# A change to a kernel

A Trainium2 kernel in Tile. Each change is traced through the code before it is run; then its result is given, and at the end why.

## The inputs

From the reference program:

~~~python
D_MODEL = 1024
BATCH = 1
SEQ = 2048
DEPTH = 2
DEC_BATCH = 1
DEC_SEQ = 512
PAST_LEN = 128
HEAD_DIM = 64
N_HEADS = D_MODEL // HEAD_DIM
N_KV_HEADS = N_HEADS // 4
GROUP = N_HEADS // N_KV_HEADS
ATTN_WIDTH = N_HEADS * HEAD_DIM
KV_WIDTH = N_KV_HEADS * HEAD_DIM
ATTN_IN_WIDTH = 2 * ATTN_WIDTH + 2 * KV_WIDTH
WINDOW = 128
BLOCK = 128
NUM_BUCKETS = 32
MAX_DISTANCE = 128
N_FGROUPS = 4
FGROUP_CH = D_MODEL // N_FGROUPS
FOURIER_WIDTH = D_MODEL
RMS_EPS = 1e-6
N_MIXERS = 2
N_ATTN_LAYERS = (DEPTH + 1) // 2
N_FOURIER_LAYERS = DEPTH // 2
kernel_name = "hybrid_window_gqa_fnet_encoder"
_drawn_inputs = setup_inputs
def setup_inputs(seed: int = 0) -> dict:
    key = jax.random.key(seed)
    ks = jax.random.split(key, 12)
    f32 = jnp.float32
    return {
        "x_prompt": jax.random.normal(ks[0], (BATCH, SEQ, D_MODEL), f32),
        "x_sample": jax.random.normal(ks[1], (DEC_BATCH, DEC_SEQ, D_MODEL), f32),
        "rel_bias": 0.5 * jax.random.normal(ks[2], (NUM_BUCKETS, N_HEADS), f32),
        "attn_norm": 1.0 + 0.02 * jax.random.normal(ks[3], (N_ATTN_LAYERS, D_MODEL), f32),
        "attn_w_in": jax.random.normal(ks[4], (N_ATTN_LAYERS, D_MODEL, ATTN_IN_WIDTH), f32) * D_MODEL ** -0.5,
        "attn_w_out": jax.random.normal(ks[5], (N_ATTN_LAYERS, ATTN_WIDTH, D_MODEL), f32) * ATTN_WIDTH ** -0.5,
        "attn_sink": 0.5 * jax.random.normal(ks[6], (N_ATTN_LAYERS, N_HEADS), f32),
        "fourier_norm": 1.0 + 0.02 * jax.random.normal(ks[7], (N_FOURIER_LAYERS, D_MODEL), f32),
        "fourier_w_gate": jax.random.normal(ks[8], (N_FOURIER_LAYERS, D_MODEL, FOURIER_WIDTH), f32) * D_MODEL ** -0.5,
        "fourier_w_out": jax.random.normal(ks[9], (N_FOURIER_LAYERS, FOURIER_WIDTH, D_MODEL), f32) * FOURIER_WIDTH ** -0.5,
        "final_norm": 1.0 + 0.02 * jax.random.normal(ks[10], (D_MODEL,), f32),
    }
def setup_inputs(seed=0):
    import zlib
    import numpy as np
    out = dict(_drawn_inputs(seed))
    spreads = {}
    factors = {'attn_norm': 8.0, 'attn_sink': 8.0, 'fourier_norm': 36.032, 'final_norm': 8.532}
    for name, (base, spread) in spreads.items():
        noise = np.random.default_rng([zlib.crc32(name.encode()), seed]).standard_normal(out[name].shape)
        drawn = base * np.exp(spread * noise) if base else spread * noise
        out[name] = __import__('jax').numpy.asarray(drawn.astype(out[name].dtype))
    for name, factor in factors.items():
        out[name] = (out[name] * factor).astype(out[name].dtype)
    return out
~~~

## The kernel

This version passes the check below. Parts that the changes do not touch are left out, as marked.

~~~python
import math
from contextlib import ExitStack
import concourse.bass as bass
from concourse import mybir
from concourse.masks import make_identity
from concourse._compat import with_exitstack
F32 = mybir.dt.float32
F32R = mybir.dt.float32r
BF16 = mybir.dt.bfloat16
I32 = mybir.dt.int32
AF = mybir.ActivationFunctionType
ALU = mybir.AluOpType
PSUM = bass.MemoryType.PSUM
ISSUE = mybir.DependencyInfo(mybir.DependencyClass.NoSync, mybir.DependencyReason.DATA)
DRAM = bass.MemoryType.DRAM
P = 128
D = 1024
SEQ = 2048
DEC = 512
T = SEQ + DEC
KD = D // P
NH = 16
HD = 64
EPS = 1e-6
WARM = 12
LAG = 3
AVLAG = 2
BIG = 1.0e30
CH = 512
CHUNKS = [(2048, SEQ, T), (0, 0, SEQ), (512, 0, SEQ), (1024, 0, SEQ), (1536, 0, SEQ)]
def f32(ap):
    return ap.bitcast(F32)
# ... lines 33 to 35 left out
):
    nc = tc.nc
    PE, ACT, DVE, POOL, SP = nc.tensor, nc.scalar, nc.vector, nc.gpsimd, nc.sync
    cpool = ctx.enter_context(tc.tile_pool(name="cpool", bufs=1))
    main = ctx.enter_context(tc.tile_pool(name="main", bufs=1))
    wstack = ctx.enter_context(ExitStack())
    wp = wstack.enter_context(tc.tile_pool(name="wp", bufs=1, side="right"))
    dram = ctx.enter_context(tc.tile_pool(name="dram", bufs=1, space=DRAM))
    psum = ctx.enter_context(tc.tile_pool(name="psum", bufs=6, space=PSUM))
    ident = cpool.tile([P, P], F32, name="ident")
    make_identity(nc, ident)
    ones = cpool.tile([P, P], F32, name="ones")
    DVE.memset(ones, 1.0)
    mhalf = cpool.tile([P, 8], F32, name="mhalf")
    POOL.memset(mhalf, -0.5)
    g0s = cpool.tile([P, KD], F32, name="g0s")
    SP.dma_start(g0s, g0.rearrange("(k p) -> p k", p=P))
    x1d = dram.tile([T, D], F32, name="x1d")
    s2d = [dram.tile([n, D], F32, name=f"s2d{i}") for i, n in enumerate((SEQ, DEC))]
    odd = dram.tile([4, 2, P, D], F32, name="odd")
    gsd = dram.tile([4, P, D], F32, name="gsd")
    def bank(name):
        return psum.tile([P, 512], F32, tag="bank", name=name)
    def inv_rms(ss, n, name):
        inv = main.tile([P, 8], F32, tag="inv", bufs=2, name=name)
        DVE.tensor_scalar(inv[:, :n], ss[:, :n], 1.0 / D, EPS, ALU.mult, ALU.add)
        POOL.tensor_tensor(inv[:, :n], inv[:, :n], mhalf[:, :n], ALU.pow)
        return inv
    def matmul3(out, a, b, start, stop, w=None):
        PE.matmul(out, a[0], b[0], start=start, stop=False)
        PE.matmul(out, a[0], b[1], start=False, stop=False)
        PE.matmul(out, a[1], b[0], start=False, stop=stop)
    def load_w(src, name, lo_engine=None):
        w32 = main.tile([P, D], F32, tag="w32", bufs=2, name=f"w32{name}")
        SP.dma_start(w32, src)
        hi = wp.tile([P, D], F32R, tag="whi", bufs=3, name=f"whi{name}")
        lo = wp.tile([P, D], F32R, tag="wlo", bufs=3, name=f"wlo{name}")
        ACT.copy(hi, w32)
        (lo_engine or POOL).tensor_tensor(lo, w32, f32(hi), ALU.subtract)
        return hi, lo
    def after(ins, anchor):
        if anchor is not None:
            tc.add_manual_dep(ins.ins, anchor.ins.name, ISSUE, reason="issue order")
    def attention_phase():
        with ExitStack() as es:
            ap = es.enter_context(tc.tile_pool(name="attn", bufs=1))
            spsum = es.enter_context(tc.tile_pool(name="spsum", bufs=1, space=PSUM))
            def stats(c):
                tok, lo_t, hi_t = CHUNKS[c]
                nt = min(640, hi_t - tok) // P
                ss = main.tile([P, 8], F32, tag="ss", bufs=2, name=f"ss{c}")
                def one(i):
                    xt = ap.tile([P, D], F32, tag="x", bufs=3, name=f"xs{c}_{i}")
                    SP.dma_start(xt, x[tok + i * P : tok + (i + 1) * P, :])
                    junk = main.tile([P, D], BF16, tag="junk", bufs=1, name=f"jk{c}_{i}")
                    sq = ACT.activation(junk, xt, AF.Square, accum_out=ss[:, i : i + 1])
                    after(sq, last_exp[0])
                return [lambda i=i: one(i) for i in range(nt)] + [lambda: inv_rms(ss, nt, f"inv{c}")]
            def spread(c, inv):
                tok, lo_t, hi_t = CHUNKS[c]
                nt = min(640, hi_t - tok) // P
                invb = ap.tile([P, 640], F32, tag="invb", name=f"invb{c}")
                for i0 in range(0, nt, 4):
                    m = min(4, nt - i0)
                    ps = bank(f"ib{c}_{i0}")
                    dg = ap.tile([P, 4, P], F32, tag="tmp", bufs=2, name=f"dg{c}_{i0}")
# ... lines 102 to 108 left out
            def make_h(c, invb):
# ... lines 110 to 112 left out
                for k in range(KD):
                    if invb is None:
                        if k % 2 == 0:
                            xk2 = wp.tile([P, 2, CH], F32, tag="uT", bufs=8, name=f"xk{c}_{k}")
                        xk = xk2[:, k % 2]
                    else:
                        xk = ap.tile([P, 640], F32, tag="xk", bufs=2, name=f"xk{c}_{k}")
# ... lines 120 to 122 left out
                    h = main.tile([P, 2, CH], F32R, tag="hT", bufs=8, name=f"h{c}_{k}")
# ... lines 124 to 127 left out
                    if n > CH:
                        if k % 4 == 0:
                            hl = wp.tile([P, 4, 2, P], F32R, tag="uT", bufs=8, name=f"hl{c}_{k}")
# ... lines 131 to 136 left out
            idle = ap.tile([P, 512], BF16, tag="s", bufs=2, name="idle")
# ... lines 138 to 144 left out
            def bias_rows():
                rowd = dram.tile([NH, 512], F32, name="rowd")
                rb = ap.tile([33, NH], F32, tag="rb", name="rb")
                DVE.memset(rb[32:33], 1.0)
                SP.dma_start(rb[:32], rel_bias)
                oh = ap.tile([33, 512], F32, tag="s", bufs=2, name="oh")
# ... lines 151 to 153 left out
                brow = ap.tile([NH, 512], F32, tag="tmp", bufs=2, name="brow")
                DVE.tensor_copy(brow, bp[:NH])
                SP.dma_start(rowd, brow)
                sk = ap.tile([P, NH], F32, tag="sk", name="sk")
# ... lines 158 to 161 left out
            for i in range(2):
                s = spsum.tile([P, 512], F32, name=f"spt{i}")
                DVE.memset(s, 0.0)
                spt.append(s)
            kwin = [ap.tile([P, 2, 768], F32R, name=f"kwin{g}") for g in range(4)]
# ... lines 167 to 169 left out
            def scaled(ps, invb, name):
                if invb is None:
                    return ps
                t = ap.tile([P, CH], F32, tag="tmp", bufs=2, name=f"sc{name}")
                DVE.tensor_tensor(t, ps, invb[:, :CH], ALU.mult)
                return t
            def kv_proj(c, hs, halo, norms=None, early=None):
# ... lines 177 to 184 left out
                def evac_k(t, ps, n, wc):
                    ps = scaled(ps, invb, f"k{t}")
                    for j in range(2):
                        kw = kwin[2 * t + j]
                        sp = ps[j * 64 : j * 64 + 64, :n]
                        cs = slice(wc, wc + n)
                        ACT.copy(kw[0:64, 0, cs], sp)
                        DVE.tensor_copy(kw[64:128, 0, cs], sp)
                        DVE.tensor_tensor(kw[0:64, 1, cs], sp, f32(kw[0:64, 0, cs]), ALU.subtract)
                        DVE.tensor_tensor(kw[64:128, 1, cs], sp, f32(kw[64:128, 0, cs]), ALU.subtract)
                wk = early or [load_w(w_in[8 + t], f"k{c}_{t}", DVE) for t in range(2)]
                def wslice(w, k, c0, n):
                    hi, lo = w[k // 4]
                    ks = slice((k % 4) * 256 + c0, (k % 4) * 256 + c0 + n)
                    return hi[:, ks], lo[:, ks]
                def cols(h, c0, n):
                    return h[0][:, c0 : c0 + n], h[1][:, c0 : c0 + n]
# ... lines 202 to 205 left out
                if halo:
# ... lines 207 to 209 left out
                    kh = ap.tile([P, 256], F32, tag="tmp", bufs=2, name=f"kh{c}")
# ... lines 211 to 222 left out
                for i0 in range(0, len(blocks), 4):
# ... lines 224 to 228 left out
                    for i, (src, c0, b) in enumerate(group):
                        v = ap.tile([P, 4, 2, HD], F32R, tag="v", bufs=6, name=f"v{c}_{b}")
                        vp = ps[i].rearrange("p (g d) -> p g d", g=4)
                        sc = 0.5
                        if inv is not None:
                            sc = ap.tile([P, 1], F32, tag="vsc", bufs=2, name=f"vsc{c}_{b}")
# ... lines 235 to 248 left out
            def qg_proj(c, p, hs, res, invb=None):
                steps = []
                st = {}
                def load():
                    st["q"] = load_w(w_in[p], f"q{c}_{p}", None if p else DVE)
                    st["g"] = load_w(w_in[12 + p], f"g{c}_{p}", None if p else DVE)
                def mm(which, k):
                    if k == 0:
                        st["ps" + which] = bank(f"{which}p{c}_{p}")
                    ks = slice(k * P, (k + 1) * P)
                    w = st[which]
                    matmul3(st["ps" + which], (w[0][:, ks], w[1][:, ks]), hs[k], k == 0, k == KD - 1)
                def evac_q():
                    ps = scaled(st["psq"], invb, f"q{p}")
                    qa = ap.tile([P, CH], F32R, tag="qa", bufs=2, name=f"qa{c}_{p}")
                    qb = ap.tile([P, CH], F32R, tag="qb", bufs=2, name=f"qb{c}_{p}")
                    ACT.activation(qa[0:64], ps[0:64], AF.Copy, scale=-0.125)
                    DVE.scalar_tensor_tensor(qa[64:128], ps[0:64], -0.125, f32(qa[0:64]), ALU.mult, ALU.subtract)
                    ACT.activation(qb[64:128], ps[64:128], AF.Copy, scale=-0.125)
                    DVE.scalar_tensor_tensor(qb[0:64], ps[64:128], -0.125, f32(qb[64:128]), ALU.mult, ALU.subtract)
                    res["q"] = (qa, qb)
                def evac_g():
                    ps = scaled(st["psg"], invb, f"g{p}")
                    th = ap.tile([P, CH], F32, tag="tmp", bufs=2, name=f"th{c}_{p}")
                    ACT.activation(th, ps, AF.Tanh, scale=0.5)
                    s = ap.tile([P, CH], F32, tag="s", bufs=2, name=f"s{c}_{p}")
                    DVE.scalar_tensor_tensor(s, th, 1.0, ps, ALU.add, ALU.mult)
                    res["s"] = s
                steps.append(load)
                for k in range(KD):
                    steps.append(lambda k=k: mm("q", k))
                steps.append(evac_q)
                for k in range(KD):
                    steps.append(lambda k=k: mm("g", k))
                steps.append(evac_g)
                return steps
            def attention(c, p, res, uTs):
# ... lines 286 to 288 left out
                def start():
                    bt = ap.tile([P, 2, 386], F32, tag="bias", bufs=2, name=f"b{c}_{p}")
                    SP.dma_start(
                        bt[:, :, 1:385],
                        bass.AP(rowd.tensor, rowd.offset + p * 1024, [[1, P], [512, 2], [1, 384]]),
                    )
                    DVE.tensor_copy(bt[:, :, 0], sk[:, 2 * p : 2 * p + 2])
                    DVE.tensor_copy(bt[:, :, 385], sk[:, 2 * p : 2 * p + 2])
                    st["bias"] = bt
                    uT = wp.tile([P, 2, CH], F32R, tag="uT", bufs=8, name=f"uT{c}_{p}")
                    uTs.append((uT[:, 0], uT[:, 1]))
                    st["uT"] = uT
                def span(b):
                    gb = tok // P + b
                    k0 = 1 if tok + b * P == lo_t else 0
                    k1 = 2 if tok + (b + 1) * P == hi_t else 3
                    return gb, k0, k1
                def scores(b, j):
# ... lines 307 to 310 left out
                    for part in range(2):
# ... lines 312 to 317 left out
                        )
                    e0, e1 = (1 + k0 * P, 386) if k1 == 3 else (0, 1 + k1 * P)
                    n = e1 - e0
                    s = ap.tile([P, 386], F32, tag="S", bufs=LAG + 2, name=f"S{c}_{p}_{b}_{j}")
                    mn = ap.tile([P, 1], F32, tag="mn", bufs=LAG + 2, name=f"mn{c}_{p}_{b}_{j}")
                    DVE.tensor_tensor_reduce(
                        out=s[:, e0:e1], in0=ps[:, 1 + e0 : 1 + e1], in1=st["bias"][:, j, 386 - e1 : 386 - e0][:, ::-1],
                        scale=1.0, scalar=3.0e38, op0=ALU.add, op1=ALU.min, accum_out=mn,
                    )
                    den = ap.tile([P, 1], F32, tag="den", bufs=LAG + 2, name=f"den{c}_{p}_{b}_{j}")
                    last_exp[0] = ACT.activation(
                        s[:, e0:e1], s[:, e0:e1], AF.Exp, bias=mn, scale=-1.0, accum_out=den
                    )
                    DVE.reciprocal(den, den)
                    ks = slice(1 + k0 * P, 1 + k1 * P)
                    DVE.tensor_scalar(s[:, ks], s[:, ks], den, None, ALU.mult)
                    st[b, j] = s
                def transp(b, j):
                    gb, k0, k1 = span(b)
                    s = st.pop((b, j))
                    if j == 0:
                        st["pt", b] = (
                            ap.tile([P, 3, 2, P], F32R, tag="pth", bufs=2, name=f"pth{c}_{p}_{b}"),
                            ap.tile([P, 3, 2, P], F32R, tag="ptl", bufs=2, name=f"ptl{c}_{p}_{b}"),
                        )
                    hi, lo = st["pt", b]
                    ps = bank(f"pt{c}_{p}_{b}_{j}").rearrange("p (k q) -> p k q", q=P)
                    for kb in range(k0, k1):
                        PE.transpose(ps[:, kb, :], s[:, 1 + kb * P : 1 + (kb + 1) * P], ident)
                    ACT.copy(hi[:, k0:k1, j, :], ps[:, k0:k1, :])
                    DVE.tensor_tensor(lo[:, k0:k1, j, :], ps[:, k0:k1, :], f32(hi[:, k0:k1, j, :]), ALU.subtract)
                def av(b):
                    gb, k0, k1 = span(b)
                    hi, lo = st.pop(("pt", b))
                    if b % 2 == 0:
                        st["av"] = bank(f"av{c}_{p}_{b}")
                    out = st["av"][:, (b % 2) * 256 : (b % 2) * 256 + 256]
                    for kb in range(k0, k1):
                        v = vblk[gb - 1 + kb][:, g].rearrange("p a d -> p (a d)")
                        for part, pt in enumerate((hi, lo)):
                            PE.matmul(
                                out, v, pt[:, kb].rearrange("p h q -> p (h q)"),
                                start=kb == k0 and part == 0, stop=kb == k1 - 1 and part == 1,
                            )
                def out_evac(b):
                    ps = st["av"].rearrange("p (b h q) -> p b h q", b=2, h=2)
                    t2 = ap.tile([64, 2, 2, P], F32, tag="t2", bufs=1, name=f"t2{c}_{p}_{b}")
                    last_evac[0] = ACT.copy(t2, ps[64:128])
                    o = ap.tile([P, 2, P], F32, tag="o", bufs=2, name=f"o{c}_{p}_{b}")
                    for j in range(2):
                        DVE.tensor_tensor(o[64 * j : 64 * j + 64], ps[0:64, :, j], t2[:, :, j], ALU.add)
                    cs = slice((b - 1) * P, (b + 1) * P)
                    of = o.rearrange("p b q -> p (b q)")
                    eng = DVE if p == 7 and b == 3 else POOL
                    eng.tensor_tensor(of, of, res["s"][:, cs], ALU.mult)
                    uT = st["uT"]
                    ACT.copy(uT[:, 0, cs], of)
                    eng.tensor_tensor(uT[:, 1, cs], of, f32(uT[:, 0, cs]), ALU.subtract)
                return start, scores, transp, av, out_evac
            def out_proj(c, uTs):
# ... lines 378 to 380 left out
                def mm(half, k):
                    if k == 0:
                        st["ps"] = [bank(f"op{c}_{half}_{i}") for i in range(4)]
                    if k % 2 == 0:
                        st["w"] = load_w(w_out[half, k // 2], f"o{c}_{half}_{k}")
                    hi, lo = st["w"]
                    ws = slice((k % 2) * 512, (k % 2) * 512 + 512)
                    for i in range(4):
                        cs = slice(i * P, (i + 1) * P)
                        a = (uTs[k][0][:, cs], uTs[k][1][:, cs])
                        matmul3(st["ps"][i], a, (hi[:, ws], lo[:, ws]), k == 0, k == KD - 1)
                def evac(half):
                    for i in range(4):
                        rows = slice(tok + i * P, tok + (i + 1) * P)
                        cols = slice(half * 512, half * 512 + 512)
                        xt = main.tile([P, 512], F32, tag="xr", bufs=3, name=f"xr{c}_{half}_{i}")
                        SP.dma_start(xt, x[rows, cols])
                        DVE.tensor_tensor(xt, xt, st["ps"][i], ALU.add)
                        SP.dma_start(x1d[rows, cols], xt)
                for half in range(2):
                    for k in range(KD):
                        steps.append(lambda half=half, k=k: mm(half, k))
                    steps.append(lambda half=half: evac(half))
                return steps
            HB = [(b, j) for b in range(4) for j in range(2)]
            tail = []
            bias = []
            def first_norms():
                bias.extend(bias_rows())
                return [s() for s in stats(0)][-1]
            for c in range(len(CHUNKS)):
                if c:
                    hs, halo = make_h(c, invb)
                for s in tail:
                    s()
                if c:
                    invb0 = kv_proj(c, hs, halo)
                else:
                    invb0 = kv_proj(c, hs, halo, first_norms, early)
                rowd, sk = bias
                uTs = []
                res = [{} for p in range(8)]
                at = [attention(c, p, res[p], uTs) for p in range(8)]
                for s in qg_proj(c, 0, hs, res[0], invb0):
                    s()
                at[0][0]()
                fill = []
                for i in range(64 + LAG + AVLAG):
                    p, n = divmod(i, 8)
                    if n == 0 and i < 64:
                        if p < 7:
                            at[p + 1][0]()
                            fill = qg_proj(c, p + 1, hs, res[p + 1], invb0)
                        else:
                            op = out_proj(c, uTs)
                            fill, rest, tail = op[:4], op[4:7], op[7:]
                    if c + 1 < len(CHUNKS):
                        if i == 24:
                            norm_steps = stats(c + 1)
                        if i >= 28 and i % 4 == 0 and norm_steps:
                            inv = norm_steps.pop(0)()
                        elif i == 56:
                            invb = spread(c + 1, inv)
                    if i < 64:
                        at[p][1](*HB[n])
# ... lines 446 to 448 left out
                    if i < 64:
                        m = len(fill) * (n + 1) // 8 - len(fill) * n // 8
                        todo = fill[len(fill) * n // 8 :][:m]
                        for s in todo[: m // 2]:
                            s()
                    k -= AVLAG
                    if 0 <= k < 64 and k % 2 == 1:
                        b = k % 8 // 2
                        at[k // 8][3](b)
                        if b % 2 == 1:
                            at[k // 8][4](b)
                    if i < 64:
                        for s in todo[m // 2 :]:
                            s()
                    elif rest:
                        rest.pop(0)()
            return tail
    def fourier_phase(tail):
        with ExitStack() as es:
            fp = es.enter_context(tc.tile_pool(name="four", bufs=1, reuse_waits="tile"))
            psum2 = es.enter_context(tc.tile_pool(name="psum2", bufs=2, space=PSUM, reuse_waits="tile"))
            gb = fp.tile([P, D], F32, tag="gb", bufs=1, name="g1b")
            SP.dma_start(gb, bass.AP(g1.tensor, g1.offset, [[0, P], [1, D]]))
            ch = fp.tile([P, 2, 2, 256], F32R, tag="tab", bufs=2, name="chan_sb")
            POOL.dma_start(ch, chan)
            mir = fp.tile([P, 8], I32, name="mir")
            SP.dma_start(mir, mirror)
            def zt(name):
                return zp.tile([P, D], F32, tag="Z", bufs=14, name=name)
            def load_res(w, name, stage):
                res, steps = [], []
                def load(half, k2):
                    w32 = stage(f"w32{name}{half}_{k2}")
                    SP.dma_start(w32, w[half, k2])
                    for kk in range(2):
                        t = fp.tile([P, 2, 512], F32R, tag="wres", bufs=16, name=f"wr{name}{half}_{k2}_{kk}")
                        src = w32[:, kk * 512 : kk * 512 + 512]
                        ACT.copy(t[:, 0], src)
                        DVE.tensor_tensor(t[:, 1], src, f32(t[:, 0]), ALU.subtract)
                        res.append((t[:, 0], t[:, 1]))
                for half in range(2):
                    for k2 in range(4):
                        steps.append(lambda half=half, k2=k2: load(half, k2))
                return res, steps
            def split_T(src, name, flip=False):
                out = []
                for hf in range(2):
                    ps = bank(f"tr{name}_{hf}")
                    for k in range(4):
                        c0 = (hf * 4 + k) * P
                        PE.transpose(ps[:, k * P : (k + 1) * P], src[:, c0 : c0 + P], ident)
                    t = main.tile([P, 2, 512], F32R, tag="hT", bufs=8, name=f"tT{name}_{hf}")
                    src4 = ps.rearrange("p (k q) -> p k q", k=4)
                    if flip:
                        src4 = src4[:, :, ::-1]
                    hi, lo = (t[:, i].rearrange("p (k q) -> p k q", k=4) for i in range(2))
                    ACT.copy(hi, src4)
                    DVE.tensor_tensor(lo, src4, f32(hi), ALU.subtract)
                    for k in range(4):
                        out.append((t[:, 0, k * P : (k + 1) * P], t[:, 1, k * P : (k + 1) * P]))
                return out
            def sumsq(src, name):
                ss = main.tile([P, 8], F32, tag="ss", bufs=2, name=f"ss{name}")
                junk = main.tile([P, D], BF16, tag="junk", bufs=1, name=f"jk{name}")
                ACT.activation(junk, src, AF.Square, accum_out=ss[:, 0:1])
                return inv_rms(ss, 1, f"inv{name}")
            def norm_T(t):
                xt = fp.tile([P, D], F32, tag="x", bufs=3, name=f"x1_{t}")
                SP.dma_start(xt, x1d[t * P : (t + 1) * P, :])
                inv = sumsq(xt, f"b{t}")
                DVE.scalar_tensor_tensor(xt, xt, inv[:, 0:1], gb, ALU.mult, ALU.mult)
                return split_T(xt, f"b{t}")
            def channel_dft(t, hT, zscale):
                z = zt(f"z{t}")
                for hf in range(2):
                    ps = bank(f"z{t}_{hf}")
                    for gg in range(2):
                        for kk in range(2):
                            matmul3(
                                ps[:, gg * 256 : gg * 256 + 256], hT[hf * 4 + gg * 2 + kk],
                                (ch[:, kk, 0], ch[:, kk, 1]), kk == 0, kk == 1,
                            )
                    ACT.activation(z[:, hf * 512 : hf * 512 + 512], ps, AF.Copy, scale=zscale)
                return z
            def gate(t, hT, halves=(0, 1)):
                for half in halves:
                    ps = psum2.tile([P, 512], F32, tag="acc", name=f"gp{t}_{half}")
                    for k in range(KD):
                        matmul3(ps, hT[k], wg[half * KD + k], k == 0, k == KD - 1)
                    th = main.tile([P, 512], F32, tag="xr", bufs=3, name=f"gt{t}_{half}")
                    ACT.activation(th, ps, AF.Tanh, scale=0.5)
                    DVE.scalar_tensor_tensor(th, th, 1.0, ps, ALU.add, ALU.mult)
                    dst, t0 = (s2d[0], t) if t < SEQ // P else (s2d[1], t - SEQ // P)
                    SP.dma_start(dst[t0 * P : (t0 + 1) * P, half * 512 : half * 512 + 512], th)
            def tt(out, a, b, op):
                DVE.tensor_tensor(out, a, b, op)
            def radix4(z, name):
                e, f = zt(f"e{name}"), zt(f"f{name}")
                tt(e, z[0], z[2], ALU.add)
                tt(z[0], z[0], z[2], ALU.subtract)
                tt(f, z[1], z[3], ALU.add)
                tt(z[1], z[1], z[3], ALU.subtract)
                w2 = zt(f"w{name}")
                tt(w2, e, f, ALU.subtract)
                tt(e, e, f, ALU.add)
                return e, w2, z[0], z[1]
            def s2_tile(name):
                return fp.tile([P, D], F32, tag="s2", bufs=3, name=name)
            def x_tile(name):
                return fp.tile([P, D], F32, tag="x", bufs=3, name=name)
            order = [[16, 17, 18, 19]] + [[a, a + 4, a + 8, a + 12] for a in range(4)]
            ahead = []
            wg, loads = load_res(w_gate, "g", s2_tile)
            for i, s in enumerate(tail):
                s()
                if i in (4, 6):
                    ahead.append(norm_T(order[0][len(ahead)]))
                if i >= 2 and loads:
                    loads.pop(0)()
            for s in loads:
                s()
            wstack.close()
            zp = es.enter_context(tc.tile_pool(name="zp", bufs=1, side="right", reuse_waits="tile"))
            todo = [t for tiles in order for t in tiles][2:]
            parts = []
            pend = []
            for gi, tiles in enumerate(order):
                zs = []
                for t in tiles:
                    hT = ahead.pop(0)
                    if todo:
                        ahead.append(norm_T(todo.pop(0)))
                    zs.append(channel_dft(t, hT, 1.0 if gi == 0 else 0.5))
                    pend.append((t, hT))
                    if len(pend) > (3 if gi == 4 else 1):
                        gate(*pend.pop(0))
                r = radix4(zs, f"r{gi}")
                if gi == 0:
                    for i in range(4):
                        SP.dma_start(gsd[i], r[i])
                else:
                    parts.append(r[:2])
                    for i in range(2):
                        SP.dma_start(odd[gi - 1, i], r[2 + i])
            gfb = fp.tile([P, D], F32, tag="gb", bufs=1, name="gfb")
            SP.dma_start(gfb, bass.AP(gf.tensor, gf.offset, [[0, P], [1, D]]))
            def rows(ap, r):
                return bass.AP(ap.tensor, ap.offset + r[0] * D, [[r[1] * D, P], [1, D]])
            def position(name, tab, gr, gs, tiles):
                s2s = []
                for r in tiles:
                    s2 = s2_tile(f"s2{name}_{r[0]}")
                    src, off = (s2d[0], 0) if r[0] < SEQ else (s2d[1], SEQ)
                    if r[2] is None:
                        SP.dma_start(s2, rows(src, (r[0] - off, r[1])))
                    else:
                        at = bass.IndirectOffsetOnAxis(ap=mir[:, r[2] : r[2] + 1], axis=0)
                        POOL.indirect_dma_start(s2, None, src, at)
                    s2s.append(s2)
                tb = fp.tile([P, 6, P], F32R, tag="tab", bufs=2, name=f"tb{name}")
                POOL.dma_start(tb.rearrange("p a c -> p (a c)"), tabs[tab])
                cs, sn, ns = [(tb[:, 2 * i], tb[:, 2 * i + 1]) for i in range(3)]
                bp = bank(f"B{name}")
                asb = main.tile([P, 4, P], F32, tag="xr", bufs=3, name=f"as{name}")
                us = [main.tile([P, D], F32, tag="w32", bufs=2, name=f"u{name}_{i}") for i in range(len(tiles))]
                for hf in range(2):
                    parts = []
                    for i, g in enumerate((gr, gs)):
                        if g is not None:
                            t = main.tile([P, 2, 512], F32R, tag="hT", bufs=8, name=f"g{name}_{hf}_{i}")
                            gv = g[:, hf * 512 : hf * 512 + 512]
                            ACT.copy(t[:, 0], gv)
                            DVE.tensor_tensor(t[:, 1], gv, f32(t[:, 0]), ALU.subtract)
                            parts.append(t)
                    def acc(out, tabs, c0, n):
                        for i, (w, t) in enumerate(zip(tabs, parts)):
                            v = [
                                t[:, part].rearrange("p (g c) -> p g c", g=2)[:, :, c0 : c0 + n]
                                for part in range(2)
                            ]
                            matmul3(out, w, v, i == 0, i == len(parts) - 1)
                    a = bank(f"A{name}_{hf}")[:, :260].rearrange("p (g c) -> p g c", g=2)
                    acc(a, (cs, ns), 0, 130)
                    b = bp[:, hf * 256 : hf * 256 + 256].rearrange("p (g c) -> p g c", g=2)
                    acc(b, (sn, cs), P, P)
                    sa = asb[:, 2 * hf : 2 * hf + 2]
                    ACT.copy(sa, a[:, :, 0:P])
                    for i, u in enumerate(us):
                        uv = u.rearrange("p (g c) -> p g c", g=4)[:, 2 * hf : 2 * hf + 2]
                        ops = (ALU.subtract, ALU.add) if i == 0 else (ALU.add, ALU.subtract)
                        ACT.copy(uv[:, :, 0 : P + 1], a[:, :, 0 : P + 1])
                        DVE.tensor_tensor(uv[:, :, 1:P], sa[:, :, 1:P], b[:, :, 1:P], ops[0])
                        DVE.tensor_tensor(uv[:, :, P + 1 : 256], sa[:, :, 1:P], b[:, :, 1:P], ops[1])
                for u, s2 in zip(us, s2s):
                    DVE.tensor_tensor(u, u, s2, ALU.mult)
                return list(zip(us, tiles))
            def finish(uT, r, last=False):
                r0 = r[0]
                dst, off = (y_prompt, 0) if r0 < SEQ else (y_sample, SEQ)
                out = rows(dst, (r0 - off, r[1]))
                if last:
                    ss = main.tile([P, 8], F32, tag="ss", bufs=2, name="ssl")
                    junk = main.tile([P, D], BF16, tag="junk", bufs=1, name="jkl")
                x2 = fp.tile([P, D], F32, tag="x", bufs=3, name=f"x2_{r0}")
                SP.dma_start(x2, rows(x1d, r))
                for half in range(2):
                    ps = psum2.tile([P, 512], F32, tag="acc", name=f"fo{r0}_{half}")
                    for k in range(KD):
                        matmul3(ps, uT[k], wo[half * KD + k], k == 0, k == KD - 1)
                    xs = x2[:, half * 512 : half * 512 + 512]
                    DVE.tensor_tensor(xs, xs, ps, ALU.add)
                    if last:
                        ACT.activation(junk[:, :512], xs, AF.Square, accum_out=ss[:, half : half + 1])
                if last:
                    DVE.tensor_tensor(ss[:, 0:1], ss[:, 0:1], ss[:, 1:2], ALU.add)
                    inv = inv_rms(ss, 1, "invl")
                    for half in range(2):
                        hs = slice(half * 512, half * 512 + 512)
                        DVE.scalar_tensor_tensor(x2[:, hs], x2[:, hs], inv[:, 0:1], gfb[:, hs], ALU.mult, ALU.mult)
                        (SP, ACT)[half].dma_start(out[:, hs], x2[:, hs])
                    return
                inv = sumsq(x2, f"f{r0}")
                DVE.scalar_tensor_tensor(x2, x2, inv[:, 0:1], gfb, ALU.mult, ALU.mult)
                SP.dma_start(out, x2)
            def pair(k1, R, base):
                if k1 == 0 or 2 * k1 == R:
                    return [(base + k1, R, None)]
                return [(base + k1, R, None), (base + R - k1, R, k1 if R == 16 else 0)]
            last_gates, pend = pend, []
            def step(*positions):
                new = [t for p in positions for t in position(*p)]
                if pend:
                    finish(*pend.pop(0))
                new = [(split_T(u, f"u{r[0]}", r[2] is not None), r) for u, r in new]
                for f in pend:
                    finish(*f)
                pend[:] = new
            def sample(k1, ids):
                gl = []
                for i in ids:
                    g = zt(f"gl{i}")
                    SP.dma_start(g, gsd[i])
                    gl.append(g)
                return f"s{k1}", 4 * k1, gl[0], gl[1] if len(gl) > 1 else None, pair(k1, 4, SEQ)
            first = position(*sample(1, (2, 3)))
            for half in range(2):
                for t, hT in last_gates:
                    gate(t, hT, (half,))
            wo, loads = load_res(w_fout, "f", x_tile)
            for s in loads:
                s()
            pend += [(split_T(u, f"u{r[0]}", r[2] is not None), r) for u, r in first]
            step(sample(0, (0,)), sample(2, (1,)))
            G = {}
            w0, w2 = ([parts[a][i] for a in range(4)] for i in range(2))
            A, S = ALU.add, ALU.subtract
            def pm(a, b, name):
                n = zt(name)
                tt(n, a, b, A)
                tt(a, a, b, S)
                return n, a
            def emit(*ks):
                step(*((f"p{k1}", k1, *G[k1], pair(k1, 16, 0)) for k1 in ks))
            e, g4r = pm(w0[0], w0[2], "e0")
            f, g4s = pm(w0[1], w0[3], "f0")
            r0, r8 = pm(e, f, "r0")
            G[0], G[8], G[4] = (r0, None), (r8, None), (g4r, g4s)
            emit(0, 8)
            c2 = math.sqrt(0.5)
            sm, df = pm(w2[1], w2[3], "sm")
            g2r = zt("g2r")
            DVE.scalar_tensor_tensor(g2r, df, c2, w2[0], ALU.mult, A)
            DVE.scalar_tensor_tensor(w2[0], df, -c2, w2[0], ALU.mult, A)
            g2s = zt("g2s")
            DVE.scalar_tensor_tensor(g2s, sm, c2, w2[2], ALU.mult, A)
            DVE.scalar_tensor_tensor(w2[2], sm, c2, w2[2], ALU.mult, S)
            G[2], G[6] = (g2r, g2s), (w2[0], w2[2])
            emit(4)
            pc, qs = [], []
            for a in range(4):
                for i, l in enumerate((pc, qs)):
                    t = zt(f"od{a}_{i}")
                    SP.dma_start(t, odd[a, i])
                    l.append(t)
            tcs, tsn = [pc[0]], [qs[0]]
            for a in range(1, 4):
# ... lines 735 to 737 left out
                c_ = zt(f"tc{a}")
                DVE.scalar_tensor_tensor(c_, pc[a], ca, tmp, ALU.mult, S)
                ACT.mul(tmp, pc[a], sa)
                DVE.scalar_tensor_tensor(qs[a], qs[a], ca, tmp, ALU.mult, A)
                tcs.append(c_)
                tsn.append(qs[a])
# ... lines 744 to 747 left out
            o0s, o1s = pm(tsn[1], tsn[3], "o0s")
            g1r, g7r = pm(e0c, o0c, "g1r")
            g1s, g7s = pm(o0s, e0s, "g1s")
            g3r, g5r = pm(e1c, o1s, "g3r")
            g5s, g3s = pm(o1c, e1s, "g5s")
            G[1], G[7], G[3], G[5] = (g1r, g1s), (g7r, g7s), (g3r, g3s), (g5r, g5s)
            for k1 in (6, 1, 7, 3, 5):
                emit(k1)
            for i, f in enumerate(pend):
                finish(*f, last=i == len(pend) - 1)
    fourier_phase(attention_phase())
def bucket(rel):
    import numpy as np
    half, exact = 16, 8
    n = np.abs(rel)
    big = exact + (np.log(np.maximum(n, 1) / exact) / math.log(128 / exact) * (half - exact)).astype(np.int32)
    return (rel > 0) * half + np.where(n < exact, n, np.minimum(big, half - 1))
def constants():
    import numpy as np
# ... lines 767 to 770 left out
    onehot[32, ~inside] = BIG
    def parts(a):
        m, e = np.frexp(a)
        hi = np.ldexp(np.round(m * 4096.0) / 4096.0, e)
        return hi.astype(np.float32), (a - hi).astype(np.float32)
    c = np.arange(256)
    ang = 2.0 * np.pi * ((c[:, None] * np.where(c <= 128, c, c - 128)[None, :]) % 256) / 256.0
    f = np.where(c[None, :] <= 128, np.cos(ang), np.sin(ang)) * 2.0 ** -9.5
    chan = np.stack([h.reshape(2, P, 256) for h in parts(f)])
    chan = np.ascontiguousarray(chan.transpose(2, 1, 0, 3))
    n2, k2 = np.arange(P)[:, None], np.arange(P)[None, :]
    tabs = []
    for k1 in range(9):
        th = 2.0 * np.pi * ((n2 * (k1 + 16 * k2)) % SEQ) / SEQ
        cs, sn = parts(np.cos(th)), parts(np.sin(th))
        tabs.append(np.concatenate([cs[0], cs[1], sn[0], sn[1], -sn[0], -sn[1]], axis=1))
    p = np.arange(P)
    mirror = np.stack([3 + 4 * (127 - p)] + [16 - k1 + 16 * (127 - p) for k1 in range(1, 8)], axis=1)
    return onehot, chan, np.stack(tabs), mirror.astype(np.int32)
def layout(x_prompt, x_sample, rel_bias, attn_norm, attn_w_in, attn_w_out, attn_sink,
# ... lines 791 to 795 left out
    def cols(a):
        return a.reshape(KD, P, -1, P).transpose(2, 1, 0, 3).reshape(-1, P, D)
    def wide(a):
        return a.reshape(2, 4, P, 256).transpose(0, 2, 1, 3).reshape(2, P, D)
    w_in = np.concatenate([cols(w[:, :1024]), wide(w[:, 1024:1280]), wide(w[:, 1280:1536]), cols(w[:, 1536:])], axis=0)
    def halves(a):
        return a.reshape(4, 2, P, 2, 512).transpose(3, 0, 2, 1, 4).reshape(2, 4, P, D)
    j = np.arange(256)
    perm = (np.arange(0, D, 256)[:, None] + np.where(j <= 128, j, 384 - j)[None, :]).reshape(-1)
    return {
        "x": x, "xT": x.T, "w_in": w_in, "w_out": halves(attn_w_out[0]), "rel_bias": rel_bias,
        "sink": attn_sink[0], "g0": attn_norm[0], "onehot": onehot,
        "w_gate": halves(fourier_w_gate[0][:, perm]), "w_fout": halves(fourier_w_out[0][perm]),
        "g1": fourier_norm[0], "gf": final_norm, "chan": chan, "tabs": tabs, "mirror": mirror,
    }
_OUTS = [((SEQ, D), 'float32'), ((DEC, D), 'float32')]
def kernel(**inputs):
# ... lines 813 to 816 left out
    from concourse.bass_utils import run_bass_kernel_spmd as _run
    nc = _bacc.Bacc("TRN2", target_bir_lowering=False, num_devices=1)
    arrays, args = {}, []
    for name, a in layout(**{k: _np.asarray(v) for k, v in inputs.items()}).items():
        a = _np.ascontiguousarray(a)
        arrays[f"in_{name}_dram"] = a
        args.append(nc.dram_tensor(f"in_{name}_dram", a.shape, _mybir.dt.from_np(a.dtype), kind="ExternalInput").ap())
    for i, (shape, dtype) in enumerate(_OUTS):
        dt = _mybir.dt.from_np(_np.dtype(dtype))
        args.append(nc.dram_tensor(f"out_{i}_dram", shape, dt, kind="ExternalOutput").ap())
    with _tile.TileContext(nc) as tc:
        encoder(tc, *args)
    r = _run(nc, [arrays], core_ids=[0])
    got = [r.results[0][f"out_{i}_dram"] for i in range(len(_OUTS))]
    return got[0].reshape(1, SEQ, D), got[1].reshape(1, DEC, D)
~~~

## The check

Each version is built for the chip and then run in the instruction-level simulator with its race detector on. The run must end, and the outputs must be finite and agree with the reference within bounds. A version can fail by a data race, a semaphore race, a deadlock, NaN or inf, wrong values, a read of memory that it has not written, or a refusal by the build. The simulator fills memory that was never written with NaN and refuses most reads of bytes that still belong to an earlier tile. Tile gives a tile its slot at its first write; tiles of one tag take their slots in the order in which the code first writes them, while other ready work may be reordered; a deadlock over slots is found when the kernel is built.

## Change 1, to the kernel above

~~~diff
--- before.py
+++ after.py
@@ -530,16 +530,21 @@
                             )
                     ACT.activation(z[:, hf * 512 : hf * 512 + 512], ps, AF.Copy, scale=zscale)
                 return z
-            def gate(t, hT, halves=(0, 1)):
+            def product(half, parts, w, name):
+                alloc = (lambda n: psum2.tile([P, 512], F32, tag="acc", name=n), bank)[half]
+                ps = [alloc(f"{name}_{half}_{i}") for i in range(len(parts))]
+                for k in range(KD):
+                    for i, t in enumerate(parts):
+                        matmul3(ps[i], t[k], w[half * KD + k], k == 0, k == KD - 1)
+                return ps
+            def gate(group, halves=(0, 1)):
                 for half in halves:
-                    ps = psum2.tile([P, 512], F32, tag="acc", name=f"gp{t}_{half}")
-                    for k in range(KD):
-                        matmul3(ps, hT[k], wg[half * KD + k], k == 0, k == KD - 1)
-                    th = main.tile([P, 512], F32, tag="xr", bufs=3, name=f"gt{t}_{half}")
-                    ACT.activation(th, ps, AF.Tanh, scale=0.5)
-                    DVE.scalar_tensor_tensor(th, th, 1.0, ps, ALU.add, ALU.mult)
-                    dst, t0 = (s2d[0], t) if t < SEQ // P else (s2d[1], t - SEQ // P)
-                    SP.dma_start(dst[t0 * P : (t0 + 1) * P, half * 512 : half * 512 + 512], th)
+                    for (t, hT), ps in zip(group, product(half, [h for t, h in group], wg, f"gp{group[0][0]}")):
+                        th = main.tile([P, 512], F32, tag="xr", bufs=3, name=f"gt{t}_{half}")
+                        ACT.activation(th, ps, AF.Tanh, scale=0.5)
+                        DVE.scalar_tensor_tensor(th, th, 1.0, ps, ALU.add, ALU.mult)
+                        dst, t0 = (s2d[0], t) if t < SEQ // P else (s2d[1], t - SEQ // P)
+                        SP.dma_start(dst[t0 * P : (t0 + 1) * P, half * 512 : half * 512 + 512], th)
             def tt(out, a, b, op):
                 DVE.tensor_tensor(out, a, b, op)
             def radix4(z, name):
@@ -574,14 +579,15 @@
             pend = []
             for gi, tiles in enumerate(order):
                 zs = []
-                for t in tiles:
+                for i, t in enumerate(tiles):
                     hT = ahead.pop(0)
+                    zs.append(channel_dft(t, hT, 1.0 if gi == 0 else 0.5))
+                    pend.append((t, hT))
                     if todo:
                         ahead.append(norm_T(todo.pop(0)))
-                    zs.append(channel_dft(t, hT, 1.0 if gi == 0 else 0.5))
-                    pend.append((t, hT))
-                    if len(pend) > (3 if gi == 4 else 1):
-                        gate(*pend.pop(0))
+                    if i % 2 and gi < 4:
+                        gate(pend)
+                        pend = []
                 r = radix4(zs, f"r{gi}")
                 if gi == 0:
                     for i in range(4):
@@ -642,34 +648,35 @@
                 for u, s2 in zip(us, s2s):
                     DVE.tensor_tensor(u, u, s2, ALU.mult)
                 return list(zip(us, tiles))
-            def finish(uT, r, last=False):
-                r0 = r[0]
-                dst, off = (y_prompt, 0) if r0 < SEQ else (y_sample, SEQ)
-                out = rows(dst, (r0 - off, r[1]))
+            def finish(group, last=False):
+                outs, x2s = [], []
+                for uT, r in group:
+                    dst, off = (y_prompt, 0) if r[0] < SEQ else (y_sample, SEQ)
+                    outs.append(rows(dst, (r[0] - off, r[1])))
+                    x2s.append(fp.tile([P, D], F32, tag="x", bufs=3, name=f"x2_{r[0]}"))
+                    SP.dma_start(x2s[-1], rows(x1d, r))
                 if last:
                     ss = main.tile([P, 8], F32, tag="ss", bufs=2, name="ssl")
                     junk = main.tile([P, D], BF16, tag="junk", bufs=1, name="jkl")
-                x2 = fp.tile([P, D], F32, tag="x", bufs=3, name=f"x2_{r0}")
-                SP.dma_start(x2, rows(x1d, r))
                 for half in range(2):
-                    ps = psum2.tile([P, 512], F32, tag="acc", name=f"fo{r0}_{half}")
-                    for k in range(KD):
-                        matmul3(ps, uT[k], wo[half * KD + k], k == 0, k == KD - 1)
-                    xs = x2[:, half * 512 : half * 512 + 512]
-                    DVE.tensor_tensor(xs, xs, ps, ALU.add)
+                    hs = slice(half * 512, half * 512 + 512)
+                    for x2, ps in zip(x2s, product(half, [u for u, r in group], wo, f"fo{group[0][1][0]}")):
+                        DVE.tensor_tensor(x2[:, hs], x2[:, hs], ps, ALU.add)
+                        if last:
+                            ACT.activation(junk[:, :512], x2[:, hs], AF.Square, accum_out=ss[:, half : half + 1])
+                    yield
+                for (uT, r), x2, out in zip(group, x2s, outs):
                     if last:
-                        ACT.activation(junk[:, :512], xs, AF.Square, accum_out=ss[:, half : half + 1])
-                if last:
-                    DVE.tensor_tensor(ss[:, 0:1], ss[:, 0:1], ss[:, 1:2], ALU.add)
-                    inv = inv_rms(ss, 1, "invl")
-                    for half in range(2):
-                        hs = slice(half * 512, half * 512 + 512)
-                        DVE.scalar_tensor_tensor(x2[:, hs], x2[:, hs], inv[:, 0:1], gfb[:, hs], ALU.mult, ALU.mult)
-                        (SP, ACT)[half].dma_start(out[:, hs], x2[:, hs])
-                    return
-                inv = sumsq(x2, f"f{r0}")
-                DVE.scalar_tensor_tensor(x2, x2, inv[:, 0:1], gfb, ALU.mult, ALU.mult)
-                SP.dma_start(out, x2)
+                        DVE.tensor_tensor(ss[:, 0:1], ss[:, 0:1], ss[:, 1:2], ALU.add)
+                        inv = inv_rms(ss, 1, "invl")
+                        for half in range(2):
+                            hs = slice(half * 512, half * 512 + 512)
+                            DVE.scalar_tensor_tensor(x2[:, hs], x2[:, hs], inv[:, 0:1], gfb[:, hs], ALU.mult, ALU.mult)
+                            (SP, ACT)[half].dma_start(out[:, hs], x2[:, hs])
+                        continue
+                    inv = sumsq(x2, f"f{r[0]}")
+                    DVE.scalar_tensor_tensor(x2, x2, inv[:, 0:1], gfb, ALU.mult, ALU.mult)
+                    SP.dma_start(out, x2)
             def pair(k1, R, base):
                 if k1 == 0 or 2 * k1 == R:
                     return [(base + k1, R, None)]
@@ -677,11 +684,11 @@
             last_gates, pend = pend, []
             def step(*positions):
                 new = [t for p in positions for t in position(*p)]
-                if pend:
-                    finish(*pend.pop(0))
+                halves = finish(pend)
+                next(halves)
                 new = [(split_T(u, f"u{r[0]}", r[2] is not None), r) for u, r in new]
-                for f in pend:
-                    finish(*f)
+                for _ in halves:
+                    pass
                 pend[:] = new
             def sample(k1, ids):
                 gl = []
@@ -692,8 +699,8 @@
                 return f"s{k1}", 4 * k1, gl[0], gl[1] if len(gl) > 1 else None, pair(k1, 4, SEQ)
             first = position(*sample(1, (2, 3)))
             for half in range(2):
-                for t, hT in last_gates:
-                    gate(t, hT, (half,))
+                for i in (0, 2):
+                    gate(last_gates[i : i + 2], (half,))
             wo, loads = load_res(w_fout, "f", x_tile)
             for s in loads:
                 s()
@@ -754,7 +761,8 @@
             for k1 in (6, 1, 7, 3, 5):
                 emit(k1)
             for i, f in enumerate(pend):
-                finish(*f, last=i == len(pend) - 1)
+                for _ in finish([f], last=i == len(pend) - 1):
+                    pass
     fourier_phase(attention_phase())
 def bucket(rel):
     import numpy as np
~~~

### Trace

1. Hunks in order.
   - `product(half, parts, w, name)` is new. Half 0 takes tag `acc` in psum2 (2 slots), half 1 takes tag `bank` (6 slots), with one tile per member of `parts`.
   - `gate(group, halves)` works on a group. It reads the `hT` tiles and writes `xr` tiles (3 slots).
   - The `order` loop now runs the DFT before `norm_T`. It gates two tokens at odd `i` while `gi < 4`, and never in `gi == 4`.
   - `finish` becomes a generator over a group. It touches `x` (3 slots), `acc`, `bank`, `ss` and `junk`.
   - `step` runs half 0, then `split_T`, then the rest.
   - The last gates go in pairs. The closing loop exhausts `finish([f])`.

2. `product`: are the operands and accumulation groups sound? Each `ps[i]` is a [128, 512] fp32 tile of 2 KiB, one bank to itself. Interleaving `i` inside `k` keeps the two groups in different banks, so a `start` clears no bits of the other group (the Trainium skill's PSUM page: the zero region is one bank by the quadrants written). `start` holds at k = 0 on the first of three matmuls, and `stop` at k = 7 on the last. The engines and dtypes are the ones the removed lines used. Nothing is wrong in the arithmetic.

3. `hT` slots in the loop. `split_T` allocates two `hT` tiles per token, so 8 slots hold four tokens. Entry: `ahead` has tokens 16 and 17, 4 slots.
   - gi 0, i 0: 16 is popped, its DFT runs, pend = [16], `norm_T(18)` makes 6 slots.
   - i 1: 17 is popped, pend = [16, 17], `norm_T(19)` makes 8 slots. The gate of both follows and reads only tiles already written; it frees 4.
   - i 2: 18 is popped, `norm_T(0)` takes two of the freed slots.
   - i 3: `norm_T(4)` takes the other two, 8 in all, then gate(18, 19).
   Does a request ever exceed 8 here? At gi 2, i 1 the same pattern gives two pending and two ahead, exactly 8. The middle of the loop fits.

4. Other tags in the same loop. Half 0 of a pair takes both `acc` slots. The next pair waits for `Tanh` and `scalar_tensor_tensor`, which are written earlier. Half 1 takes 2 of 6 `bank` slots. The `th` tiles rotate through 3 `xr` slots, each released by its own store. `order[0]`'s first two tokens still come from the tail. These waits all point backwards.

5. Last group, gi = 4, tokens 3, 7, 11, 15. `todo` has 18 entries and loses one per iteration, so it empties at gi 4, i 1. pend is [] on entry, because gi 3 gated at i 3.
   - i 0: pend = [3], ahead = [7, 11], 6 slots.
   - i 1: pend = [3, 7], ahead = [11, 15], 8 slots. `if i % 2 and gi < 4` is false, so no gate runs.
   - i 2 and i 3: pend = [3, 7, 11, 15], ahead empty, still 8 slots.
   So `last_gates` holds four tokens and every `hT` slot. Before the change, pend entered with 1, grew to 4 at i 2, was gated to 3, and again ended at 3. That held 6 slots and left 2.

6. What comes between? `first = position(*sample(1, (2, 3)))` precedes the gates of `last_gates`. `sample` passes both `gl[0]` and `gl[1]`, so `gr` and `gs` are both set. In `position`, hf 0 runs `t = main.tile([P, 2, 512], F32R, tag="hT", bufs=8, ...)` and writes it with `ACT.copy(t[:, 0], gv)`. This first write needs an `hT` slot, and all eight belong to tokens 3, 7, 11 and 15.

7. Could the scheduler bring a last gate forward and free a slot? A token's two tiles hold k 0 to 3 and k 4 to 7. `product` walks all eight k in each half, so every one of the eight tiles is read in half 0 and again in half 1. A slot is therefore released only after a half 1 matmul. Half 1 allocates with `bank(...)`.
   In the code, the first writes of tag `bank` in `position` are `A{name}_0`, then `B{name}`, then `A{name}_1`, all before the gates' half 1 tiles. First writes within a tag keep code order. `A{name}_0` is first written by `acc(a, (cs, ns), 0, 130)`, whose moving operands are `parts`, the very `hT` tiles that have no slot.

8. The cycle written out: the `g` tile of hf 0 waits for an `hT` slot. That slot waits for a half 1 matmul of a last gate. The matmul's `bank` tile waits for the first write of `A{name}_0`. That write reads the `g` tile. Spare banks do not open it, since it is the order in the tag that binds.
   A second ring exists. The second pair in half 0 needs `acc` slots, whose release needs `th` in `xr`. The first `th` is written after `asb`, tag `xr`, and `asb` is filled from `a`, which again needs the `g` tile. No ready work outside breaks either ring.

9. Could one of the eight slots be free after all? Their DFT reads are finished, but the gate reads remain for all four tokens. The earlier users in `attention_phase` and the tail are gone. The count of eight stands against `bufs=8`.

10. `step` and `finish`, briefly. pend has at most 2 members, 4 `hT` slots held until half 1. `position` adds 2 `g` tiles at a time, and their matmuls do not depend on `finish`. `split_T` of two new results then takes 4, total 8 once the `g` tiles are released. This fits, with no spare slot. `x` takes 2 of 3 slots, `acc` 2 of 2.
   Is the last half run? `for _ in halves` resumes the generator through the second yield to the stores, and `pend[:] = new` follows. The final `finish([f], last=...)` is exhausted too, and `ss`/`junk` are written before they are read. These places close.

11. Weighing: steps 5 to 8 give a slot cycle that no schedule avoids, and a cycle over slots is found while the kernel is built. The tight counts of step 10 close, and no data or value fault was found before that point. The forecast is a deadlock on tag `hT` at the first tile of `position` for `s1`.

Verdict before the run: it deadlocks (chance of passing: 4 in 100).

### Result

The version deadlocked.

~~~text
DeadlockException: Deadlock detected!
Tile s2s2_2050_15510 (needed by I-15511, InstDMACopy from kernel.py::609) is waiting for a slot of tag 's2' of pool 'four' (bufs=3); all of that tag's slots are held by s2s0_2048_15474, s2s1_2049_15076, s2s1_2051_15078.
Tile wrf0_0_0_15376 (needed by I-15377, InstTensorCopy from kernel.py::486) is waiting for a slot of tag 'wres' of pool 'four' (bufs=16); all of that tag's slots are held by wrg0_0_0_12821, wrg0_0_1_12824, wrg0_1_0_12841, wrg0_1_1_12844, wrg0_2_0_12892, wrg0_2_1_12895, wrg0_3_0_12912, wrg0_3_1_12915, wrg1_0_0_12963, wrg1_0_1_12966, wrg1_1_0_12983, wrg1_1_1_12986, wrg1_2_0_13009, wrg1_2_1_13012, wrg1_3_0_13029, wrg1_3_1_13032.
Tile w32f0_3_15398 (needed by I-15399, InstDMACopy from kernel.py::482) is waiting for a slot of tag 'x' of pool 'four' (bufs=3); all of that tag's slots are held by w32f0_0_15374, w32f0_1_15382, w32f0_2_15390.
Tile tbs2_15512 (needed by I-15513, InstDMACopy from kernel.py::615) is waiting for a slot of tag 'tab' of pool 'four' (bufs=2); all of that tag's slots are held by tbs0_15476, tbs1_15082.
Tile gs1_0_0_15088 (needed by I-15089, InstTensorCopy from kernel.py::626) is waiting for a slot of tag 'hT' of pool 'main' (bufs=8); all of that tag's slots are held by tTb11_0_14936, tTb11_1_14944, tTb15_0_14990, tTb15_1_14998, tTb3_0_14701, tTb3_1_14709, tTb7_0_14755, tTb7_1_14763.
Tile gp11_0_0_15200 (needed by I-15202, InstMatmult from kernel.py::65) is waiting for a slot of tag 'acc' of pool 'psum2' (bufs=2); all of that tag's slots are held by gp3_0_0_15142, gp3_0_1_15143.
Tile od1_0_16174 (needed by I-16175, InstDMACopy from kernel.py::738) is waiting for a slot of tag 'Z' of pool 'zp' (bufs=14); all of that tag's slots are held by e0_15702, er1_13964, er2_14423, g2r_15942, g2s_15945, gl0_15470, gl1_15472, gl2_15072, gl3_15074, od0_0_16170, od0_1_16172, r0_15708, wr1_13970, wr3_14888.
[cut]
~~~

## Trying a fix

Steps 5 to 8 found it: `gs1_0_0` waits while the `tTb` tiles of tokens 3, 7, 11 and 15 hold all 8 `hT` slots. A repair must gate 3 and 7 before `position` and let `last_gates` hold one pair.

~~~diff
--- before.py
+++ after.py
@@ -586,5 +586,5 @@
                     if todo:
                         ahead.append(norm_T(todo.pop(0)))
-                    if i % 2 and gi < 4:
+                    if i % 2 and (gi < 4 or i < 3):
                         gate(pend)
                         pend = []
@@ -700,6 +700,5 @@
             first = position(*sample(1, (2, 3)))
             for half in range(2):
-                for i in (0, 2):
-                    gate(last_gates[i : i + 2], (half,))
+                gate(last_gates, (half,))
             wo, loads = load_res(w_fout, "f", x_tile)
             for s in loads:
~~~

Tokens 3 and 7 are gated at gi 4, i 1, so 11 and 15 hold 4 `hT` slots and the four `g` tiles of `s1` fit in the other 4. The last pair takes both `acc` slots once per half, and no empty group reaches `group[0]`. The risk is a fault hidden behind the deadlock in `step`: its count is 4 held, 4 `g` tiles, then 4 from `split_T`, tight but closed by earlier `bank` work. Chance of passing: 90 in 100.

The patched version passed the check.

The run confirms that the patched version builds and agrees with the reference; it was not run on a chip. The patch cures the fault and keeps the pairs, but tokens 3 and 7 lose their place after `position`. "A repair must gate 3 and 7" is too strong: the kernel before the change passed with only two `hT` slots free at that point, which is what gating one token frees. "both `acc` slots once per half" is false: half 1 uses `bank`. Neither hunk was run alone.

## Why change 1 failed

The rule that decides the case: a tile waits until a slot of its tag is free, and tiles of one tag are first written in code order, as the check states. So the last gates' half 1 matmuls cannot go ahead of `A{name}_0` in `bank`. Before the change, the old loop kept `pend` at 3 in gi 4, so 2 of the 8 `hT` slots were free for the `g` tiles of hf 0.

On a chip. The build stops while the instructions are being ordered, so no program exists and nothing reaches a chip.

The trace in hindsight. The forecast was right, and by the true cause. Step 5 decided it with the count of eight; steps 6 to 8 closed the cycle through the `g` tile and the code order in `bank`. The message bears out the `hT` wait and the `acc` wait of step 8; the `xr` and `bank` links are not in its printed part. In the patched version `asb` still comes before the first last-gate `th`, but the `g` tile has a slot, so that ring does not close. The passing run fits the closed counts of step 10 for `step` and `finish`. No deciding step used left-out lines.

To carry over. When a change regroups deferred work, count at the hand-over the tiles that the deferred calls still hold against `bufs`, and check whether code written before those calls first needs a slot of the same tag and a tag whose order the calls must follow.
